# A change to a kernel

A Trainium2 kernel in raw Bass. Each change is traced through the code before it is run; then its result is given, and at the end why.

## The inputs

From the reference program:

~~~python
D_MODEL = 1024
BATCH = 1
SEQ = 256
DEPTH = 2
N_META = 16
D_FF = 2816
NORM_EPS = 1e-6
RET_HEADS = 4
RET_DK = 128
RET_DV = 128
RET_CHUNK = 128
GDN_HEADS = 4
GDN_DK = 128
GDN_DV = 128
GDN_CONV = 4
GDN_CHUNK = 64
GDN_QKV = 2 * GDN_HEADS * GDN_DK + GDN_HEADS * GDN_DV
SWA_HEADS = 8
SWA_KV_HEADS = 2
SWA_DH = 64
SWA_WINDOW = 128
SB_HEADS = 8
SB_DH = 64
ATT_BLOCK = 128
AB_WIDTHS = (RET_HEADS * RET_DK, RET_HEADS * RET_DK, RET_HEADS * RET_DV, RET_HEADS * RET_DV,
             GDN_QKV, GDN_HEADS * GDN_DV, GDN_HEADS, GDN_HEADS)
AB_IN = 2 * RET_HEADS * RET_DK + 2 * RET_HEADS * RET_DV + GDN_QKV + GDN_HEADS * GDN_DV + 2 * GDN_HEADS
AB_OUT = RET_HEADS * RET_DV + GDN_HEADS * GDN_DV
CD_WIDTHS = (SWA_HEADS * SWA_DH, SWA_KV_HEADS * SWA_DH, SWA_KV_HEADS * SWA_DH,
             SB_HEADS * SB_DH, SB_HEADS * SB_DH, SB_HEADS * SB_DH)
CD_IN = SWA_HEADS * SWA_DH + 2 * SWA_KV_HEADS * SWA_DH + 3 * SB_HEADS * SB_DH
_drawn_inputs = setup_inputs
def setup_inputs(seed: int = 0) -> dict:
    key = jax.random.key(seed)
    ks = jax.random.split(key, 16)
    f32 = jnp.float32
    n_even = (DEPTH + 1) // 2
    n_odd = DEPTH // 2
    def dense(k, shape, fan_in):
        return jax.random.normal(k, shape, f32) * fan_in ** -0.5
    x = jax.random.normal(ks[0], (BATCH, SEQ, D_MODEL), f32)
    meta_tokens = jax.random.normal(ks[1], (N_META, D_MODEL), f32)
    norm_gains = 1.0 + 0.01 * jax.random.normal(ks[2], (DEPTH, 6, D_MODEL), f32)
    ffn_w_gate = dense(ks[3], (DEPTH, 2, D_MODEL, D_FF), D_MODEL)
    ffn_w_up = dense(ks[4], (DEPTH, 2, D_MODEL, D_FF), D_MODEL)
    ffn_w_down = dense(ks[5], (DEPTH, 2, D_FF, D_MODEL), D_FF)
    ab_w_in = dense(ks[6], (n_even, D_MODEL, AB_IN), D_MODEL)
    ab_conv_w = dense(ks[7], (n_even, GDN_CONV, GDN_QKV), GDN_CONV)
    ab_a_log = jnp.log(jax.random.uniform(ks[8], (n_even, GDN_HEADS), f32, 1.0, 16.0))
    dt = jnp.exp(jax.random.uniform(ks[9], (n_even, GDN_HEADS), f32, math.log(1e-3), math.log(1e-1)))
    ab_dt_bias = dt + jnp.log(-jnp.expm1(-dt))
    ab_out_norm = 1.0 + 0.01 * jax.random.normal(ks[10], (n_even, GDN_DV), f32)
    ab_w_out = dense(ks[11], (n_even, AB_OUT, D_MODEL), AB_OUT)
    cd_w_in = dense(ks[12], (n_odd, D_MODEL, CD_IN), D_MODEL)
    cd_sinks = jax.random.normal(ks[13], (n_odd, SWA_HEADS), f32)
    cd_w_out = dense(ks[14], (n_odd, CD_OUT, D_MODEL), CD_OUT)
    return {"x": x, "meta_tokens": meta_tokens, "norm_gains": norm_gains,
            "ffn_w_gate": ffn_w_gate, "ffn_w_up": ffn_w_up, "ffn_w_down": ffn_w_down,
            "ab_w_in": ab_w_in, "ab_conv_w": ab_conv_w, "ab_a_log": ab_a_log, "ab_dt_bias": ab_dt_bias,
            "ab_out_norm": ab_out_norm, "ab_w_out": ab_w_out,
            "cd_w_in": cd_w_in, "cd_sinks": cd_sinks, "cd_w_out": cd_w_out}
def setup_inputs(seed=0):
    import zlib
    import numpy as np
    out = dict(_drawn_inputs(seed))
    spreads = {}
    factors = {'ab_out_norm': 8.0, 'cd_sinks': 8.0}
    for name, (base, spread) in spreads.items():
        noise = np.random.default_rng([zlib.crc32(name.encode()), seed]).standard_normal(out[name].shape)
        drawn = base * np.exp(spread * noise) if base else spread * noise
        out[name] = __import__('jax').numpy.asarray(drawn.astype(out[name].dtype))
    for name, factor in factors.items():
        out[name] = (out[name] * factor).astype(out[name].dtype)
    return out
~~~

## The kernel

This version passes the check below. Parts that the changes do not touch are left out, as marked.

~~~python
from contextlib import ExitStack
import concourse.bass as bass
from concourse import mybir
import numpy as np
F32 = mybir.dt.float32
F32R = mybir.dt.float32r
ALU = mybir.AluOpType
ACT = mybir.ActivationFunctionType
AX = mybir.AxisListType
P = 128
N_META = 16
SEQ = 256
T = N_META + SEQ
D = 1024
KD = D // P
FF = 2816
KF = FF // P
EPS = 1e-6
CB = 256
KH = KF // 2
RAW = KH * CB
NRAW = 4
NW = 2
NPAIR = FF // CB
NBLK = D // CB
BANK = 512
LN_HALF = float(np.log(0.5))
LN_QSCALE = float(-0.5 * np.log(128.0))
EXP_SET = "natural_log_exp_and_others"
SILU_SET = "silu_and_others"
AB_IN = 4104
CD_IN = 2304
AB_CHUNKS = AB_IN // CB
CD_CHUNKS = CD_IN // CB
# ... lines 35 to 38 left out
TP = 2 * P + TAIL
# ... lines 40 to 44 left out
HS, DH = 8, 64
# ... lines 46 to 49 left out
HS, DH = 8, 64
# ... lines 51 to 54 left out
HS, DH = 8, 64
# ... lines 56 to 90 left out
class Steps:
    def __init__(self, engine, sem):
        self.engine, self.sem, self.n, self.loop = engine, sem, 0, 0
    def done(self, ins):
        ins.then_inc(self.sem, 1)
        self.n += 1
        self.engine.wait_ge(self.sem, self.n + self.loop)
    def enter(self, i, steps):
        self.loop, self.until = i * steps, self.n + steps
    def leave(self, steps, count):
        assert self.n == self.until
        self.n += steps * (count - 1)
        self.loop = 0
def build(nc, a, c, out):
# ... lines 105 to 108 left out
    def sb(name, free, dtype=F32, parts=P):
        size = 4
        for n in free:
            size *= n
        t = at(name, [parts, *free], dtype, place[0])
        place[0] += size + (-size) % 64
        return t
    def sem(name):
        return ctx.enter_context(nc.semaphore(name))
    with ctx:
        raw = sb("raw", [NRAW, RAW])
        w_hi = sb("w_hi", [NW, RAW], F32R)
        w_lo = sb("w_lo", [NW, RAW], F32R)
        hT = sb("hT", [KD, T])
        yT = sb("yT", [KD, T])
        u_hi = sb("u_hi", [KD, T], F32R)
        u_lo = sb("u_lo", [KD, T], F32R)
        ss = sb("ss", [T])
        lnv = sb("lnv", [T])
        rstd = sb("rstd", [2, T])
        ident = sb("ident", [P])
        ones = sb("ones", [P])
        gains = sb("gains", [12 * KD])
# ... lines 132 to 134 left out
        convw = sb("convw", [4 * 12])
        w_ba = sb("w_ba", [KD, 2 * HG])
        dt4 = sb("dt4", [HG])
        alog4 = sb("alog4", [HG])
        out_norm = sb("out_norm", [1])
        scratch = place[0]
# ... lines 141 to 147 stand in the diff
        x_tok = at("x_tok", [P, 3, D], F32, arena)
        g_tok = at("g_tok", [12 * KD, P], F32, arena + 3 * D * 4)
        o_tok = at("o_tok", [P, 2, D], F32, arena)
        cw_tok = at("cw_tok", [4 * 12, P], F32, arena + 3 * D * 4 + P * 4)
# ... lines 152 to 196 left out
        sbq = sb("sbq", [HS // 2, T])
        sbk = sb("sbk", [HS // 2, T])
        sbv = sb("sbv", [HS // 2, T])
        cq = sb("cq", [HS // 2, TP])
        kdup = sb("kdup", [2, T])
        cv = sb("cv", [T])
        window = sb("window", [3, T])
        before = sb("before", [SBW])
# ... lines 205 to 216 left out
        ps = ctx.enter_context(nc.psum_tensor("ps", [P, 8, BANK], F32))
# ... lines 218 to 220 left out
        s_gT = sem("gains_transposed")
        s_gains = sem("gains_ready")
        s_xT = sem("input_transposed")
        s_raw = [sem(f"raw_loaded_{i}") for i in range(NRAW)]
        s_hi = sem("hi_split")
        s_lo = sem("lo_split")
# ... lines 227 to 238 stand in the diff
        s_ulo = sem("u_lo_ready")
        s_act = sem("act_step")
        s_dve = sem("dve_step")
# ... lines 242 to 244 left out
        s_cwT = sem("conv_weights_transposed")
        s_cwc = sem("conv_weights_copied")
# ... lines 247 to 309 left out
        s_cdc = sem("cd_chunk_copied")
# ... lines 311 to 349 left out
        subs, n, f = [], 0, 0
        for kind, layer in SUBLAYERS:
# ... lines 352 to 355 left out
        def rows(n):
            for kind, b, _, _ in subs:
                if b <= n < b + SIZES[kind]:
                    return KH if kind == "ffn" and n - b >= 2 * NPAIR else KD
        def gain(layer, s, m):
            g = (layer * 6 + s) * KD + m
# ... lines 362 to 367 stand in the diff
            return 4 - 4 * (j % 2)
        XB = 2
        @block.sync
        def _(sp):
            sp.dma_start(ident[:, :], c["c_ident"]).then_inc(s_const, 16)
            sp.dma_start(x_tok[:, 0, :], a["x"][0, 0:P, :]).then_inc(s_in, 16)
            sp.dma_start(x_tok[:, 1, :], a["x"][0, P:2 * P, :]).then_inc(s_in, 16)
            sp.dma_start(x_tok[0:N_META, 2, :], a["meta_tokens"]).then_inc(s_in, 16)
            sp.dma_start(cw_tok[:, :], a["ab_conv_w"][0].rearrange("k (m p) -> (k m) p", p=P)).then_inc(s_in, 16)
            sp.dma_start(g_tok[:, :], a["norm_gains"].rearrange("l s (m p) -> (l s m) p", p=P)).then_inc(s_in, 16)
# ... lines 378 to 381 left out
            for k, (kind, b, layer, f) in enumerate(subs):
# ... lines 383 to 405 left out
                if kind == "ab":
                    w_in = a["ab_w_in"][0].rearrange("(k p) c -> p k c", p=P)
                    w_out = a["ab_w_out"][0].rearrange("(k p) c -> p k c", p=P)
                    for n, c0 in enumerate(AB_ORDER):
                        load(b + n, w_in[:, :, c0:c0 + CB])
                        if n == 4:
                            sp.wait_ge(s_used, NW + b + 1)
                            sp.dma_start(rope[:, :, :], c["c_rope"]).then_inc(s_tab, 16)
                            sp.dma_start(decay[:, :, :], c["c_decay"]).then_inc(s_tab, 16)
                    for blk in range(NBLK):
                        load(b + AB_CHUNKS + blk, w_out[:, :, blk * CB:(blk + 1) * CB])
                if kind == "cd":
                    w_in = a["cd_w_in"][0].rearrange("(k p) c -> p k c", p=P)
                    w_out = a["cd_w_out"][0].rearrange("(k p) c -> p k c", p=P)
                    for n in range(CD_CHUNKS):
# ... lines 421 to 426 stand in the diff
                            for h in range(4):
                                sp.dma_start(sinks2[h * TAIL:(h + 1) * TAIL, :],
                                             a["cd_sinks"][:, 2 * h:2 * h + 2].to_broadcast([TAIL, 2])).then_inc(s_cdtab, 16)
                    for blk in range(NBLK):
                        load(b + CD_CHUNKS + blk, w_out[:, :, blk * CB:(blk + 1) * CB])
            for t in range(2):
                sp.wait_ge(s_oc, 2 * t + 2)
                sp.dma_start(out[0, t * P:(t + 1) * P, :], o_tok[:, t, :]).then_inc(s_out, 16)
# ... lines 435 to 442 stand in the diff
                        pool.memset(t[:, :, T:TP], 0.0).then_inc(s_pads, 1)
# ... lines 444 to 449 stand in the diff
            step = Steps(act, s_act)
            def hi(n, i=0):
                if n >= n_chunks:
                    return
                act.wait_ge(s_raw[n % NRAW], 16 * (n // NRAW + 1) + i * 16)
# ... lines 455 to 489 stand in the diff
                act.activation(u_hi[:, m, :], yT[:, m, :], ACT.Copy).then_inc(s_mhi, 1)
            def out_projection(k, b):
                for blk in range(NBLK):
                    hi(b + blk + 2) if blk < 3 else None
                    y_block(k, blk, b + blk)
            def ab(k, b):
                act.preload_act_table_set(SILU_SET)
                for st in range(AB_CHUNKS + 2):
# ... lines 498 to 500 left out
                    if n in AB_GATES:
                        act.wait_ge(s_used, NW + b + n + 1)
                        to, m = (rg, n - 6) if n < 8 else (gz, n - 8)
# ... lines 504 to 516 left out
                    if n in AB_CONV:
                        act.wait_ge(s_conv, n + 1)
                        to, m = (gq, gk, gv)[n // 2], 2 * (n % 2)
                        act.activation(to[:, m:m + 2, 0:T], cacc[:, n % 2, :, :], ACT.Silu).then_inc(s_csilu, 1)
                    v = st - 12
                    if 0 <= v < 4:
# ... lines 523 to 526 left out
                        act.activation(l2r[:, :, :], l2r[:, :, :], ACT.Exp, scale=-0.5,
                                       bias=LN_QSCALE if v < 2 else 0.0).then_inc(s_l2r, 1)
# ... lines 529 to 560 left out
                for r in range(3):
                    for g, (lo_, hi_) in enumerate(GROUPS):
                        act.wait_ge(s_round, 3 * r + g + 1)
                        for z in range(2):
                            src = blocks(4 * g + z, lo_, hi_) if g < 2 else ps[:, 0, z * P:(z + 1) * P]
                            ins = act.activation(PP[:, z, lo_:hi_, :], src, ACT.Copy)
                        ins.then_inc(s_P, 1)
                for m in range(3):
                    for g, (lo_, hi_) in enumerate(GROUPS[:2]):
                        act.wait_ge(s_w1, 2 * m + g + 1)
                        act.activation(w1[:, lo_:hi_, :], blocks(4 * g, lo_, hi_), ACT.Copy).then_inc(s_w1c, 1)
                for t, (lo_, hi_) in enumerate(GROUPS):
                    act.wait_ge(s_vn, t + 1)
                    act.activation(vnew[:, 0:hi_ - lo_, :], blocks(1, lo_, hi_), ACT.Copy).then_inc(s_vnc, 1)
                    act.wait_ge(s_o, t + 1)
                    act.activation(O[:, lo_:hi_, :], blocks(2, lo_, hi_), ACT.Copy).then_inc(s_oc2, 1)
                act.wait_ge(s_oc2, 3)
                act.activation(PP[:, 0, :, :], O, ACT.Square).then_inc(s_osq, 1)
                act.wait_ge(s_oss, 1)
                step.done(act.activation(r9[:, :], r9[:, :], ACT.Ln, bias=EPS, scale=1.0 / P))
                act.activation(r9[:, :], r9[:, :], ACT.Exp, scale=-0.5).then_inc(s_ort, 1)
# ... lines 582 to 606 stand in the diff
                for t in range(3):
                    act.activation(sbv_tok[:, t, :], ps[:, 5 + t, :], ACT.Copy).then_inc(s_vTc, 1)
                def stick_scores(x):
# ... lines 610 to 612 left out
                    act.activation(zs[:, :, :], ps[:, 0:4, 0:SBW], ACT.Copy, scale=DH ** -0.5).then_inc(s_zc, 1)
# ... lines 614 to 616 left out
                    act.activation(sp1[:, :, :], sp1[:, :, :], ACT.Ln, bias=1.0).then_inc(s_sp, 1)
# ... lines 618 to 623 left out
                for u in range(UNITS):
                    n, keys = unit_shape(u)
                    act.wait_ge(s_wm, u + 1)
                    for m in range(n):
                        act.activation(unit_probs(u)[:, m, :], unit_probs(u)[:, m, :], ACT.Exp,
                                       bias=wmx[:, u % 2, 0, m:m + 1], accum_out=wmx[:, u % 2, 2, m:m + 1])
# ... lines 630 to 642 left out
                    src = ps[:, 6 + u % 2, :]
# ... lines 644 to 651 left out
                act.activation(u_hi[:, 0:4, :], yT[:, 0:4, :], ACT.Copy).then_inc(s_mhi, 1)
# ... lines 653 to 656 left out
                act.wait_ge(s_soc, 2)
                act.activation(u_hi[:, 4:8, :], yT[:, 4:8, :], ACT.Copy).then_inc(s_mhi, 1)
# ... lines 659 to 685 stand in the diff
                else:
                    cd(k, b)
                post_norm(k, kind)
        @block.vector
        def _(dve):
# ... lines 691 to 696 stand in the diff
                dve.wait_ge(s_hi, n + 1 + i * 4)
# ... lines 698 to 715 stand in the diff
                    dve.tensor_tensor(ss[:, :], y_sq[:, q % 2, 0, :], y_sq[:, q % 2, 1, :], ALU.add).then_inc(s_ss, 1)
# ... lines 717 to 722 stand in the diff
                for m in range(KD + 1):
                    if m < KD:
                        dve.scalar_tensor_tensor(yT[:, m, :], hT[:, m, :], gain(layer, norm_of(k), m), rstd[:, 1, :],
                                                 ALU.mult, ALU.mult).then_inc(s_u32, 1)
                    if m:
# ... lines 728 to 743 stand in the diff
                dve.tensor_tensor(u_lo[:, m, :], yT[:, m, :], u_hi[:, m, :].bitcast(F32), ALU.subtract).then_inc(s_mlo, 1)
            def out_projection(k, b):
                for blk in range(NBLK):
                    lo(b + blk + 2) if blk < 3 else None
                    add_squares(k, blk)
            def conv(n):
                for m in range(2):
                    src, tile_ = ps[:, 2 * (n % 2) + m, :], 2 * n + m
# ... lines 752 to 762 left out
            def ab(k, b):
                for st in range(AB_CHUNKS + 2):
# ... lines 765 to 780 left out
                    if n in AB_ROT:
# ... lines 782 to 784 left out
                        to, m = (rq, rk)[(n - 10) // 2], 2 * (n % 2)
# ... lines 786 to 878 left out
                for r in range(1, 4):
                    for g, (lo_, hi_) in enumerate(GROUPS):
                        dve.wait_ge(s_round, 3 * r + g + 1)
                        for z in range(2):
                            src = blocks(4 * g + 2 + z, lo_, hi_) if g < 2 else ps[:, 2, z * P:(z + 1) * P].unsqueeze(1)
# ... lines 884 to 916 left out
                dve.tensor_reduce(r9[:, :], PP[:, 0, :, :], AX.X, ALU.add).then_inc(s_oss, 1)
                dve.wait_ge(s_ort, 1)
                dve.tensor_tensor(O, O, over(r9[:, :], [P, 9, P]), ALU.mult).then_inc(s_on, 1)
                dve.wait_ge(s_ot, 1)
                for t, (c0, n) in enumerate(TOK):
                    src = blocks(4 + t, 0, 4) if t < 2 else \
                        ps[:, 6, 0:P].rearrange("p (h t) -> p h t", t=TAIL)[:, :, 0:n]
                    ins = dve.scalar_tensor_tensor(yT[:, 4:8, c0:c0 + n], src, out_norm[:, :], gz[:, :, c0:c0 + n],
                                                   ALU.mult, ALU.mult)
                ins.then_inc(s_m32, 1)
# ... lines 927 to 934 stand in the diff
                for u in range(UNITS):
                    n, keys = unit_shape(u)
                    t = (0, 1, 1, 2)[u]
                    sink = (sinks8[:, 0, :], sinks8[:, 1, 0:4], sinks8[:, 1, 4:8], sinks2[:, :])[u]
                    neg_max, sink_exp, total, sink_arg = (wmx[:, u % 2, z, 0:n] for z in range(4))
                    dve.wait_ge(s_ws, u + 1)
                    if u >= 2:
                        dve.wait_ge(s_wt, u - 1)
                    for m0, src in unit_scores(u):
                        w = src.shape[1]
                        ins = dve.scalar_tensor_tensor(unit_probs(u)[:, m0:m0 + w, :], src, DH ** -0.5,
                                                       window[:, t:t + 1, 0:keys].to_broadcast([P, w, keys]),
                                                       ALU.mult, ALU.add)
                    step.done(ins)
                    step.done(dve.tensor_reduce(neg_max, unit_probs(u), AX.X, ALU.max))
                    step.done(dve.tensor_tensor(neg_max, neg_max, sink, ALU.max))
                    step.done(dve.tensor_tensor(sink_arg, sink, neg_max, ALU.subtract))
                    dve.tensor_scalar(neg_max, neg_max, -1.0, None, ALU.mult).then_inc(s_wm, 1)
                    dve.wait_ge(s_we, u + 1)
                    step.done(dve.tensor_tensor(total, total, sink_exp, ALU.add))
                    step.done(dve.reciprocal(total, total))
                    dve.tensor_tensor(unit_probs(u), unit_probs(u), over(total, [P, n, keys]), ALU.mult).then_inc(s_wp, 1)
                split_lo(2)
                for x in range(2):
                    dve.wait_ge(s_zc, x + 1)
                    step.done(dve.tensor_scalar(lb[:, :, :], zs[:, :, :], 0.0, None, ALU.min))
                    dve.wait_ge(s_sp, x + 1)
                    step.done(dve.tensor_tensor(lb[:, :, :], lb[:, :, :], sp1[:, :, :], ALU.subtract))
                    step.done(dve.tensor_tensor(lm[:, :, :], lb[:, :, :], zs[:, :, :], ALU.subtract))
                    valid = before[:, :].unsqueeze(1).to_broadcast([P, 4, SBW])
                    dve.tensor_tensor(lm[:, :, :], lm[:, :, :], valid, ALU.mult).then_inc(s_lm, 1)
                    dve.wait_ge(s_cum, x + 1)
                    dve.tensor_tensor(zs[:, :, :], lb[:, :, :], ps[:, 4:8, 0:SBW], ALU.add).then_inc(s_aw, 1)
                    dve.wait_ge(s_ae, x + 1)
# ... lines 969 to 1010 stand in the diff
                    dve.tensor_copy(o_tok[:, t, g * BANK:(g + 1) * BANK], ps[:, 2 + 2 * t + g, :]).then_inc(s_oc, 1)
# ... lines 1012 to 1018 stand in the diff
                        if ready and m == 0:
                            ready(kk)
                        w = slice(kk * CB + m * P, kk * CB + m * P + P)
                        wh, wl = w_hi[:, n % NW, w], w_lo[:, n % NW, w]
                        o = ps[:, bank + m, 0:T]
# ... lines 1024 to 1042 stand in the diff
            def out_projection(b, half0):
                for blk in range(NBLK):
# ... lines 1045 to 1062 stand in the diff
                                o = ps[h * TAIL:h * TAIL + w, 7, 8 * t:8 * t + 8]
# ... lines 1064 to 1069 stand in the diff
                            pe.wait_ge(s_rot, n - 11)
                        for m in range(2):
                            ins = mm(ps[:, 4 + m, 0:T], swap[:, :], qraw[:, m, :])
# ... lines 1073 to 1215 left out
                    ins.then_inc(s_o, 1)
                pe.wait_ge(s_on, 1)
                for q in range(9):
# ... lines 1219 to 1229 stand in the diff
                for t, (k0, _) in enumerate(SB_TILES):
                    for m in range(4):
                        ins = pe.transpose(ps[:, 5 + t, m * P:(m + 1) * P], sbv[:, m, k0:k0 + P], ident[:, :])
                ins.then_inc(s_vT, 1)
                pe.wait_ge(s_cdpad, 1)
                def half(s):
                    return slice(s * DH, (s + 1) * DH)
                def window_scores(u):
                    if u:
                        pe.wait_ge(s_wm, u)
                    for h in range(HS):
                        s_, t_ = h % 2, h // 2
                        q, kk = cq[half(s_), t_, :], kdup[half(s_), h // 4, :]
# ... lines 1243 to 1250 left out
                for u in range(UNITS):
# ... lines 1252 to 1256 left out
                    for m in range(n):
                        src = unit_probs(u)[:, m, :]
# ... lines 1259 to 1270 left out
                    for h in range(HS):
                        s_, t_, g_ = h % 2, h // 2, slice(h // 4 * DH, h // 4 * DH + DH)
# ... lines 1273 to 1295 left out
                for x in range(2):
# ... lines 1297 to 1309 left out
                    for h in range(4 * x, 4 * x + 4):
                        for j, (k0, q0) in enumerate(SB_TILES):
                            ins = mm(ps[half(h % 2), 4 + h // 2 % 2, q0:T], sbv_tok[:, j, h * DH:(h + 1) * DH],
                                     zs[:, h % 4, offs[j]:offs[j] + T - q0], j == 0, j == 2)
                    ins.then_inc(s_so, 1)
# ... lines 1315 to 1336 stand in the diff
                    pair(b, f, NPAIR - 2)
                    pair(b, f, NPAIR - 1)
                    for blk in range(NBLK):
                        for half in range(2):
# ... lines 1341 to 1351 stand in the diff
                    pe.wait_ge(s_h, KD // 2 * len(subs) + 2 * g + 2)
                    for m in range(4):
                        src = hT[:, 4 * g + m, N_META + t * P:N_META + (t + 1) * P]
                        ins = pe.transpose(ps[:, 2 + 2 * t + g, m * P:(m + 1) * P], src, ident[:, :])
# ... lines 1356 to 1369 left out
~~~

## The check

Each version is built for the chip and then run in the instruction-level simulator with its race detector on. The run must end, and the outputs must be finite and agree with the reference within bounds. A version can fail by a data race, a semaphore race, a deadlock, NaN or inf, wrong values, a read of memory that it has not written, or a refusal by the build. The simulator fills memory that was never written with NaN and refuses most reads of bytes that still belong to an earlier tile.

## Change 1, to the kernel above

~~~diff
--- before.py
+++ after.py
@@ -141,7 +141,7 @@
         gates = sb("gates", [2, 2, T])
         prod = sb("prod", [2, 2, T])
         y_sq = sb("y_sq", [2, 2, T])
-        h_sq = sb("h_sq", [2, 2, T])
+        h_sq = sb("h_sq", [KD // 2, 2, T])
         arena = place[0]
         hid_hi = at("hid_hi", [P, KF, T], F32R, arena)
         hid_lo = at("hid_lo", [P, KF, T], F32R, arena + KF * T * 4)
@@ -227,12 +227,19 @@
         s_used = sem("chunk_used")
         s_silu = sem("silu_ready")
         s_hid = sem("hidden_ready")
+        s_prod = sem("hidden_product_ready")
+        s_hhi = sem("hidden_hi_ready")
+        s_gs = sem("gate_scaled")
+        s_ytile = sem("last_output_tile_but_one")
+        s_ysq0 = sem("first_tile_squared")
         s_ysq = sem("y_squared")
         s_ss = sem("y_squares_added")
         s_ysum = sem("y_sum_ready")
         s_h = sem("h_group_ready")
         s_hsq = sem("h_squared")
+        s_hadd = sem("h_squares_added")
         s_hsum = sem("h_squares_summed")
+        s_pool = sem("pool_step")
         s_rstd = sem("rstd_ready")
         s_u32 = sem("u32_ready")
         s_uhi = sem("u_hi_ready")
@@ -362,6 +369,10 @@
             return gains[:, g:g + 1]
         def norm_of(k):
             return 2 * (k % 3)
+        def sum_bank(kind):
+            return 7 if kind == "cd" else 1
+        def rstd_two(slot):
+            return rstd[:, slot:slot + 1, :].to_broadcast([P, 2, T])
         def two(b):
             return ps[:, b:b + 2, 0:T]
         def pair_banks(j):
@@ -421,6 +432,7 @@
                         load(b + n, w_in[:, :, n * CB:(n + 1) * CB])
                         if n == 4:
                             sp.wait_ge(s_used, NW + b + 1)
+                            sp.wait_ge(s_hsum, k + 1)
                             sp.dma_start(window[:, :, :], c["c_window"]).then_inc(s_cdtab, 16)
                             sp.dma_start(before[:, :], c["c_before"]).then_inc(s_cdtab, 16)
                             sp.dma_start(sinks8[:, 1, :], a["cd_sinks"].to_broadcast([P, HS])).then_inc(s_cdtab, 16)
@@ -435,8 +447,14 @@
             sp.wait_ge(s_out, 32)
         @block.gpsimd
         def _(pool):
+            step = Steps(pool, s_pool)
             pool.memset(ones[:, :], 1.0).then_inc(s_ones, 1)
-            for kind, b, _, _ in subs:
+            for k, (kind, b, _, _) in enumerate(subs):
+                if kind != "ab":
+                    for g in range(1, KD // 2):
+                        pool.wait_ge(s_hsq, KD // 2 * k + g + 1)
+                        step.done(pool.tensor_tensor(h_sq[:, 0, :, :], h_sq[:, 0, :, :], h_sq[:, g, :, :], ALU.add))
+                    pool.tensor_tensor(h_sq[:, 0, 0, :], h_sq[:, 0, 0, :], h_sq[:, 0, 1, :], ALU.add).then_inc(s_hadd, 1)
                 if kind == "ab":
                     pool.wait_ge(s_used, NW + b + 1)
                     for t in (gq, gk, gv):
@@ -444,6 +462,7 @@
                     pool.memset(ba[:, :, :], 0.0).then_inc(s_pads, 1)
                 if kind == "cd":
                     pool.wait_ge(s_used, NW + b + 1)
+                    pool.wait_ge(s_hsum, k + 1)
                     pool.memset(cq[:, :, T:TP], 0.0).then_inc(s_cdpad, 1)
         @block.scalar
         def _(act):
@@ -455,35 +474,51 @@
                 act.wait_ge(s_used, n + 1 + i * 4)
                 act.activation(w_hi[:, n % NW, 0:rows(n) * CB], raw[:, n % NRAW, 0:rows(n) * CB], ACT.Copy)\
                     .then_inc(s_hi, 1)
-            def silu(b, f, j, i=0):
-                act.wait_ge(s_used, NW + b + 2 * j + 1 + i * 4)
-                act.wait_ge(s_hid, NPAIR * f + j + 1 + i * 2)
-                act.activation(gates[:, j % 2, :, :], two(pair_banks(j)), ACT.Silu).then_inc(s_silu, 1)
+            def silu(f, j, i=0):
+                act.wait_ge(s_gs, NPAIR * f + j + 1 + i * 2)
+                act.activation(gates[:, j % 2, :, :], gates[:, j % 2, :, :], ACT.Silu).then_inc(s_silu, 1)
+            def hidden_hi(f, j, i=0):
+                act.wait_ge(s_prod, 2 + NPAIR * f + j + 1 + i * 2)
+                act.activation(hid_hi[:, bass.ds(i * 4 + 2 * j, 2), :], prod[:, j % 2, :, :], ACT.Copy).then_inc(s_hhi, 1)
             def y_block(k, blk, n):
-                q = NBLK * k + blk
-                act.wait_ge(s_used, NW + n + 1)
-                act.activation(yT[:, 2 * blk:2 * blk + 2, :], two(2 * blk), ACT.Copy)
+                q, layer = NBLK * k + blk, subs[k][2]
                 if q >= 2:
                     act.wait_ge(s_ss, q - 1)
-                act.activation(y_sq[:, q % 2, :, :], two(2 * blk), ACT.Square).then_inc(s_ysq, 1)
-            def inverse_root(slot, log_scale):
-                step.done(act.activation(lnv[:, :], ps[:, slot, 0:T], ACT.Ln, bias=EPS, scale=1.0 / D))
+                last = blk == NBLK - 1
+                if last:
+                    act.wait_ge(s_ytile, k + 1)
+                    act.activation(y_sq[:, q % 2, 0, :], ps[:, 2 * blk, 0:T], ACT.Square).then_inc(s_ysq0, 1)
+                    act.activation(yT[:, 2 * blk, :], ps[:, 2 * blk, 0:T], ACT.Copy,
+                                   scale=gain(layer, norm_of(k) + 1, 2 * blk))
+                act.wait_ge(s_used, NW + n + 1)
+                if last:
+                    act.activation(y_sq[:, q % 2, 1, :], ps[:, 2 * blk + 1, 0:T], ACT.Square).then_inc(s_ysq, 1)
+                else:
+                    act.activation(y_sq[:, q % 2, :, :], two(2 * blk), ACT.Square).then_inc(s_ysq, 1)
+                for m in range(2 * blk + last, 2 * blk + 2):
+                    act.activation(yT[:, m, :], ps[:, m, 0:T], ACT.Copy, scale=gain(layer, norm_of(k) + 1, m))
+            def inverse_root(slot, bank, log_scale):
+                step.done(act.activation(lnv[:, :], ps[:, bank, 0:T], ACT.Ln, bias=EPS, scale=1.0 / D))
                 act.activation(rstd[:, slot, :], lnv[:, :], ACT.Exp, bias=log_scale, scale=-0.5).then_inc(s_rstd, 1)
             def post_norm(k, kind):
                 act.wait_ge(s_ysum, k + 1)
-                inverse_root(0, LN_HALF if kind == "ffn" else 0.0)
-            def pre_norm(k):
+                inverse_root(0, 0, LN_HALF if kind == "ffn" else 0.0)
+            def pre_norm(k, kind, layer, b):
                 for g in range(KD // 2):
-                    q = KD // 2 * k + g
-                    act.wait_ge(s_h, q + 1)
-                    if q >= 2:
-                        act.wait_ge(s_hsum, q - 1)
-                    act.activation(h_sq[:, q % 2, :, :], hT[:, 2 * g:2 * g + 2, :], ACT.Square).then_inc(s_hsq, 1)
-                act.wait_ge(s_hsum, KD // 2 * (k + 1))
-                inverse_root(1, 0.0)
-                for m in range(KD):
-                    act.wait_ge(s_u32, KD * k + m + 1)
-                    act.activation(u_hi[:, m, :], yT[:, m, :], ACT.Copy).then_inc(s_uhi, 1)
+                    act.wait_ge(s_h, KD // 2 * k + g + 1)
+                    if kind != "ab":
+                        for m in (2 * g, 2 * g + 1):
+                            act.activation(u_hi[:, m, :], hT[:, m, :], ACT.Copy, scale=gain(layer, norm_of(k), m))\
+                                .then_inc(s_uhi, 1)
+                    act.activation(h_sq[:, g, :, :], hT[:, 2 * g:2 * g + 2, :], ACT.Square).then_inc(s_hsq, 1)
+                if kind != "ab":
+                    hi(b + 1)
+                act.wait_ge(s_hsum, k + 1)
+                inverse_root(1, sum_bank(kind), 0.0)
+                if kind == "ab":
+                    for m in range(KD):
+                        act.wait_ge(s_u32, m + 1)
+                        act.activation(u_hi[:, m, :], yT[:, m, :], ACT.Copy).then_inc(s_uhi, 1)
             def split_hi(half):
                 act.wait_ge(s_m32, half + 1)
                 m = slice(4 * (half % 2), 4 * (half % 2) + 4)
@@ -582,25 +617,8 @@
                 split_hi(1)
                 out_projection(k, b + AB_CHUNKS)
             def cd(k, b):
-                for st in range(CD_CHUNKS + 1):
+                for st in range(1, CD_CHUNKS + 1):
                     hi(b + st + 1)
-                    n = st - 1
-                    if n < 0:
-                        continue
-                    act.wait_ge(s_used, NW + b + n + 1)
-                    bank = 2 * (n % 2)
-                    if n < 2:
-                        ins = act.activation(cq[:, 2 * n:2 * n + 2, 0:T], two(bank), ACT.Copy)
-                    elif n == 2:
-                        for head in range(2):
-                            for half in range(2):
-                                act.activation(kdup[half * DH:(half + 1) * DH, head, :],
-                                               ps[head * DH:(head + 1) * DH, bank, 0:T], ACT.Copy)
-                        ins = act.activation(cv[:, :], ps[:, bank + 1, 0:T], ACT.Copy)
-                    else:
-                        to, m = (sbq, sbk, sbv)[(n - 3) // 2], 2 * ((n - 3) % 2)
-                        ins = act.activation(to[:, m:m + 2, :], two(bank), ACT.Copy)
-                    ins.then_inc(s_cdc, 1)
                 act.wait_ge(s_vT, 1)
                 act.activation(cv_tok[:, 0:2, :], ps[:, 4, 0:2 * P].rearrange("p (t c) -> p t c", c=P), ACT.Copy)
                 act.activation(cv_tok[0:16, 2, :], ps[0:16, 4, 2 * P:3 * P], ACT.Copy)
@@ -659,27 +677,30 @@
                 out_projection(k, b + CD_CHUNKS)
             act.preload_act_table_set(EXP_SET)
             hi(0)
+            act.wait_ge(s_gains, 1)
             for k, (kind, b, layer, f) in enumerate(subs):
-                pre_norm(k)
+                pre_norm(k, kind, layer, b)
                 if kind == "ffn":
                     act.preload_act_table_set(SILU_SET)
-                    hi(b + 1)
                     hi(b + 2)
+                    silu(f, 0)
                     with act.Fori(0, (NPAIR - 3) // 2) as i:
                         for s in (1, 2):
                             hi(b + 2 * s + 1, i)
-                            silu(b, f, s - 1, i)
+                            hidden_hi(f, s - 1, i)
                             hi(b + 2 * s + 2, i)
+                            silu(f, s, i)
                     for s in range(NPAIR - 2, NPAIR + NBLK):
                         hi(b + 2 * s + 1)
                         if s <= NPAIR:
-                            silu(b, f, s - 1)
-                            if s == NPAIR:
-                                act.preload_act_table_set(EXP_SET)
+                            hidden_hi(f, s - 1)
                         else:
-                            blk = s - NPAIR - 1
-                            y_block(k, blk, b + 2 * s - 1)
+                            y_block(k, s - NPAIR - 1, b + 2 * s - 1)
                         hi(b + 2 * s + 2)
+                        if s < NPAIR:
+                            silu(f, s)
+                        if s == NPAIR - 1:
+                            act.preload_act_table_set(EXP_SET)
                     y_block(k, NBLK - 1, b + SIZES[kind] - 1)
                 elif kind == "ab":
                     ab(k, b)
@@ -691,6 +712,7 @@
             step = Steps(dve, s_dve)
             dve.sem_inc(s_lo, NRAW)
             dve.sem_inc(s_hid, 2)
+            dve.sem_inc(s_prod, 2)
             def lo(n, i=0):
                 if n >= n_chunks:
                     return
@@ -698,18 +720,24 @@
                 src, dst = raw[:, n % NRAW, 0:rows(n) * CB], w_lo[:, n % NW, 0:rows(n) * CB]
                 dve.tensor_tensor(dst, src, w_hi[:, n % NW, 0:rows(n) * CB].bitcast(F32), ALU.subtract)\
                     .then_inc(s_lo, 1)
-            def hidden(b, f, j, i=0):
+            def scale_gate(b, f, j, i=0):
+                dve.wait_ge(s_used, NW + b + 2 * j + 1 + i * 4)
+                dve.wait_ge(s_prod, NPAIR * f + j + 1 + i * 2)
+                dve.tensor_tensor(gates[:, j % 2, :, :], two(pair_banks(j)), rstd_two(1), ALU.mult).then_inc(s_gs, 1)
+            def product(b, f, j, i=0):
                 dve.wait_ge(s_used, NW + b + 2 * j + 2 + i * 4)
                 dve.wait_ge(s_silu, NPAIR * f + j + 1 + i * 2)
                 dve.wait_ge(s_hid, NPAIR * f + j + 1 + i * 2)
                 step.done(dve.tensor_tensor(prod[:, j % 2, :, :], gates[:, j % 2, :, :], two(pair_banks(j) + 2), ALU.mult))
+                dve.tensor_tensor(prod[:, j % 2, :, :], prod[:, j % 2, :, :], rstd_two(1), ALU.mult).then_inc(s_prod, 1)
+            def hidden_lo(f, j, i=0):
+                dve.wait_ge(s_hhi, NPAIR * f + j + 1 + i * 2)
                 to = bass.ds(i * 4 + 2 * j, 2)
-                step.done(dve.tensor_copy(hid_hi[:, to, :], prod[:, j % 2, :, :]))
                 dve.tensor_tensor(hid_lo[:, to, :], prod[:, j % 2, :, :], hid_hi[:, to, :].bitcast(F32), ALU.subtract)\
                     .then_inc(s_hid, 1)
             def add_squares(k, blk):
                 q = NBLK * k + blk
-                dve.wait_ge(s_ysq, q + 1)
+                dve.wait_ge(s_ysq0, k + 1) if blk == NBLK - 1 else dve.wait_ge(s_ysq, q + 1)
                 if blk == 0:
                     if k:
                         dve.wait_ge(s_ysum, k)
@@ -717,6 +745,7 @@
                 else:
                     dve.wait_ge(s_ss, q)
                     step.done(dve.tensor_tensor(ss[:, :], ss[:, :], y_sq[:, q % 2, 0, :], ALU.add))
+                    dve.wait_ge(s_ysq, q + 1)
                     dve.tensor_tensor(ss[:, :], ss[:, :], y_sq[:, q % 2, 1, :], ALU.add).then_inc(s_ss, 1)
             def normed_input(k, layer):
                 dve.wait_ge(s_rstd, 2 * k + 1)
@@ -728,16 +757,25 @@
                         dve.wait_ge(s_uhi, KD * k + m)
                         dve.tensor_tensor(u_lo[:, m - 1, :], yT[:, m - 1, :], u_hi[:, m - 1, :].bitcast(F32),
                                           ALU.subtract).then_inc(s_ulo, 1)
-            def update_h(k, layer):
-                dve.wait_ge(s_rstd, 2 * k + 2)
-                for g in range(KD // 2):
-                    for m in (2 * g, 2 * g + 1):
-                        ins = dve.scalar_tensor_tensor(yT[:, m, :], yT[:, m, :], gain(layer, norm_of(k) + 1, m),
-                                                       rstd[:, 0, :], ALU.mult, ALU.mult)
-                        if m % 2:
-                            step.done(ins)
-                    dve.tensor_tensor(hT[:, 2 * g:2 * g + 2, :], hT[:, 2 * g:2 * g + 2, :], yT[:, 2 * g:2 * g + 2, :],
-                                      ALU.add).then_inc(s_h, 1)
+            def update_h(g):
+                m = slice(2 * g, 2 * g + 2)
+                step.done(dve.tensor_tensor(yT[:, m, :], yT[:, m, :], rstd_two(0), ALU.mult))
+                dve.tensor_tensor(hT[:, m, :], hT[:, m, :], yT[:, m, :], ALU.add).then_inc(s_h, 1)
+            def input_lo(k, layer, g):
+                for m in (2 * g, 2 * g + 1):
+                    dve.wait_ge(s_uhi, KD * k + m + 1)
+                    dve.scalar_tensor_tensor(u_lo[:, m, :], hT[:, m, :], gain(layer, norm_of(k), m),
+                                             u_hi[:, m, :].bitcast(F32), ALU.mult, ALU.subtract).then_inc(s_ulo, 1)
+            def make_input(k, kind, layer):
+                if k:
+                    dve.wait_ge(s_rstd, 2 * k)
+                for g in range(KD // 2 + 1):
+                    if k and g < KD // 2:
+                        update_h(g)
+                    if g and kind in ("ffn", "cd"):
+                        input_lo(k, layer, g - 1)
+                if kind == "ab":
+                    normed_input(k, layer)
             def split_lo(half):
                 dve.wait_ge(s_mhi, half + 1)
                 m = slice(4 * (half % 2), 4 * (half % 2) + 4)
@@ -927,8 +965,25 @@
                 split_lo(1)
                 out_projection(k, b + AB_CHUNKS)
             def cd(k, b):
-                for st in range(CD_CHUNKS + 1):
+                dve.wait_ge(s_rstd, 2 * k + 1)
+                for st in range(1, CD_CHUNKS + 1):
                     lo(b + st + 1)
+                    n = st - 1
+                    dve.wait_ge(s_used, NW + b + n + 1)
+                    bank = 2 * (n % 2)
+                    if n < 2:
+                        ins = dve.tensor_tensor(cq[:, 2 * n:2 * n + 2, 0:T], two(bank), rstd_two(1), ALU.mult)
+                    elif n == 2:
+                        for head in range(2):
+                            src = slice(head * DH, (head + 1) * DH)
+                            for half in range(2):
+                                dve.tensor_tensor(kdup[half * DH:(half + 1) * DH, head, :], ps[src, bank, 0:T],
+                                                  rstd[src, 1, :], ALU.mult)
+                        ins = dve.tensor_tensor(cv[:, :], ps[:, bank + 1, 0:T], rstd[:, 1, :], ALU.mult)
+                    else:
+                        to, m = (sbq, sbk, sbv)[(n - 3) // 2], 2 * ((n - 3) % 2)
+                        ins = dve.tensor_tensor(to[:, m:m + 2, :], two(bank), rstd_two(1), ALU.mult)
+                    ins.then_inc(s_cdc, 1)
                 dve.wait_ge(s_cdtab, 16 * 7)
                 step.done(dve.tensor_copy(sinks8[:, 0, :].rearrange("p (s a) -> p s a", s=2),
                                           sinks8[:, 1, :].rearrange("p (a s) -> p s a", s=2)))
@@ -969,42 +1024,51 @@
                     dve.tensor_tensor(zs[:, :, :], zs[:, :, :], valid, ALU.mult).then_inc(s_am, 1)
                 split_lo(3)
                 out_projection(k, b + CD_CHUNKS)
+            dve.wait_ge(s_gT, 1)
+            dve.tensor_copy(gains[:, :], ps[:, 0, 0:12 * KD]).then_inc(s_gains, 1)
+            dve.wait_ge(s_cwT, 1)
+            dve.tensor_copy(convw[:, :], ps[:, 1, 0:4 * 12]).then_inc(s_cwc, 1)
+            dve.wait_ge(s_gains, 1)
             for g in range(2):
                 dve.wait_ge(s_xT, 3 * g + 3)
                 for t, (n, c0) in enumerate(((P, N_META), (P, N_META + P), (N_META, 0))):
                     src = ps[:, XB + 2 * t + g, 0:4 * n].rearrange("p (m t) -> p m t", m=4)
                     ins = dve.tensor_copy(hT[:, 4 * g:4 * g + 4, c0:c0 + n], src)
                 ins.then_inc(s_h, 2)
-            dve.wait_ge(s_gT, 1)
-            step.done(dve.tensor_copy(gains[:, :], ps[:, 0, 0:12 * KD]))
-            dve.wait_ge(s_cwT, 1)
-            dve.tensor_copy(convw[:, :], ps[:, 1, 0:4 * 12]).then_inc(s_cwc, 1)
             lo(0)
             for k, (kind, b, layer, f) in enumerate(subs):
-                normed_input(k, layer)
+                make_input(k, kind, layer)
                 if kind == "ffn":
                     lo(b + 1)
                     lo(b + 2)
+                    dve.wait_ge(s_rstd, 2 * k + 1)
+                    scale_gate(b, f, 0)
                     with dve.Fori(0, (NPAIR - 3) // 2) as i:
-                        step.enter(i, 4)
+                        step.enter(i, 2)
                         for s in (1, 2):
                             lo(b + 2 * s + 1, i)
-                            hidden(b, f, s - 1, i)
+                            product(b, f, s - 1, i)
                             lo(b + 2 * s + 2, i)
-                    step.leave(4, (NPAIR - 3) // 2)
+                            scale_gate(b, f, s, i)
+                            hidden_lo(f, s - 1, i)
+                    step.leave(2, (NPAIR - 3) // 2)
                     for s in range(NPAIR - 2, NPAIR + NBLK):
                         lo(b + 2 * s + 1)
                         if s <= NPAIR:
-                            hidden(b, f, s - 1)
+                            product(b, f, s - 1)
                         else:
                             add_squares(k, s - NPAIR - 1)
                         lo(b + 2 * s + 2)
+                        if s < NPAIR:
+                            scale_gate(b, f, s)
+                        if s <= NPAIR:
+                            hidden_lo(f, s - 1)
                     add_squares(k, NBLK - 1)
                 elif kind == "ab":
                     ab(k, b)
                 else:
                     cd(k, b)
-                update_h(k, layer)
+            make_input(len(subs), "none", 0)
             for t in range(2):
                 for g in range(2):
                     dve.wait_ge(s_oT, 2 * t + g + 1)
@@ -1012,7 +1076,7 @@
         @block.tensor
         def _(pe):
             pe.sem_inc(s_used, NW)
-            def tiles(n, bank, rhs_hi, rhs_lo, i=0, first=True, last=True, ready=None):
+            def tiles(n, bank, rhs_hi, rhs_lo, i=0, first=True, last=True, ready=None, final=False):
                 pe.wait_ge(s_lo, NRAW + n + 1 + i * 4)
                 for m in range(2):
                     for kk in range(rows(n)):
@@ -1024,19 +1088,42 @@
                         pe.matmul(o, wh, rhs_hi[:, kk, :], start=first and kk == 0, stop=False)
                         pe.matmul(o, wh, rhs_lo[:, kk, :], start=False, stop=False)
                         ins = pe.matmul(o, wl, rhs_hi[:, kk, :], start=False, stop=last and kk == rows(n) - 1)
+                    if final and m == 0:
+                        ins.then_inc(s_ytile, 1)
                 ins.then_inc(s_used, 1)
-            def pair(b, f, j, i=0, ready=None):
-                pe.wait_ge(s_hid, NPAIR * f + j + 1 + i * 2)
-                tiles(b + 2 * j, pair_banks(j), u_hi, u_lo, i, ready=ready)
+            def first_tiles(k, n, bank):
+                pe.wait_ge(s_lo, NRAW + n + 1)
+                for g in range(KD // 2 + 1):
+                    for lo_pass, g_ in ((False, g), (True, g - 1)):
+                        if not 0 <= g_ < KD // 2:
+                            continue
+                        for kk in (2 * g_, 2 * g_ + 1):
+                            pe.wait_ge(s_ulo if lo_pass else s_uhi, KD * k + kk + 1)
+                            for m in range(2):
+                                w = slice(kk * CB + m * P, kk * CB + m * P + P)
+                                wh, wl = w_hi[:, n % NW, w], w_lo[:, n % NW, w]
+                                o = ps[:, bank + m, 0:T]
+                                if lo_pass:
+                                    ins = pe.matmul(o, wh, u_lo[:, kk, :], start=False, stop=kk == KD - 1,
+                                                    skip_group_check=True)
+                                else:
+                                    pe.matmul(o, wh, u_hi[:, kk, :], start=kk == 0, stop=False, skip_group_check=True)
+                                    pe.matmul(o, wl, u_hi[:, kk, :], start=False, stop=False, skip_group_check=True)
+                ins.then_inc(s_used, 1)
+            def pair(b, f, j, i=0):
+                pe.wait_ge(s_prod, NPAIR * f + j + 1 + i * 2)
+                tiles(b + 2 * j, pair_banks(j), u_hi, u_lo, i)
                 tiles(b + 2 * j + 1, pair_banks(j) + 2, u_hi, u_lo, i)
-            def pre_norm_sum(k):
-                for g in range(KD // 2):
-                    q = KD // 2 * k + g
-                    pe.wait_ge(s_hsq, q + 1)
-                    for m in range(2):
-                        ins = pe.matmul(ps[:, 1, 0:T], ones[:, :], h_sq[:, q % 2, m, :],
-                                        start=g == 0 and m == 0, stop=g == KD // 2 - 1 and m == 1)
-                    ins.then_inc(s_hsum, 1)
+            def pre_norm_sum(k, kind):
+                o = ps[:, sum_bank(kind), 0:T]
+                if kind != "ab":
+                    pe.wait_ge(s_hadd, sum(s_[0] != "ab" for s_ in subs[:k + 1]))
+                    ins = pe.matmul(o, ones[:, :], h_sq[:, 0, 0, :], start=True, stop=True)
+                else:
+                    for m in range(KD):
+                        pe.wait_ge(s_hsq, KD // 2 * k + m // 2 + 1)
+                        ins = pe.matmul(o, ones[:, :], h_sq[:, m // 2, m % 2, :], start=m == 0, stop=m == KD - 1)
+                ins.then_inc(s_hsum, 1)
             def post_norm_sum(k):
                 pe.wait_ge(s_ss, NBLK * (k + 1))
                 pe.matmul(ps[:, 0, 0:T], ones[:, :], ss[:, :], start=True, stop=True).then_inc(s_ysum, 1)
@@ -1045,18 +1132,18 @@
                     def ready(kk):
                         if kk % 4 == 0:
                             pe.wait_ge(s_mlo, half0 + kk // 4 + 1)
-                    tiles(b + blk, 2 * blk, u_hi, u_lo, ready=ready if blk == 0 else None)
+                    tiles(b + blk, 2 * blk, u_hi, u_lo, ready=ready if blk == 0 else None, final=blk == NBLK - 1)
             def mm(o, lhsT, rhs, start=True, stop=True):
                 return pe.matmul(o, lhsT, rhs, start=start, stop=stop, skip_group_check=True)
-            def ab(k, b, ready):
+            def ab(k, b):
                 for n in range(AB_CHUNKS):
                     if n >= 2:
                         if n - 2 in AB_CONV:
                             pe.wait_ge(s_conv, n - 1)
                         else:
                             pe.wait_ge(s_evac, n - 7)
-                    tiles(b + n, 2 * (n % 2), u_hi, u_lo, ready=ready if n == 0 else None)
                     if n == 0:
+                        first_tiles(k, b, 0)
                         pe.wait_ge(s_const, 16 * 8)
                         for t, (c0, w) in enumerate(TOK):
                             for h in range(HG if t == 2 else 1):
@@ -1064,6 +1151,8 @@
                                 for kk in range(KD):
                                     ins = mm(o, yT[:, kk, c0:c0 + w], w_ba[:, kk, :], kk == 0, kk == KD - 1)
                         ins.then_inc(s_ba, 1)
+                    else:
+                        tiles(b + n, 2 * (n % 2), u_hi, u_lo)
                     if n - 1 in AB_ROT:
                         pe.wait_ge(s_evac, n - 6)
                         if n > 11:
@@ -1219,11 +1308,15 @@
                     ins = pe.transpose(ps[:, 4 + q // 4, q % 4 * P:(q % 4 + 1) * P], O[:, q, :], ident[:, :])
                 ins.then_inc(s_ot, 1)
                 out_projection(b + AB_CHUNKS, 0)
-            def cd(k, b, ready):
+            def cd(k, b):
                 for n in range(CD_CHUNKS):
                     if n >= 2:
                         pe.wait_ge(s_cdc, n - 1)
-                    tiles(b + n, 2 * (n % 2), u_hi, u_lo, ready=ready if n == 0 else None)
+                    if n == 0:
+                        first_tiles(k, b, 0)
+                        pre_norm_sum(k, "cd")
+                    else:
+                        tiles(b + n, 2 * (n % 2), u_hi, u_lo)
                 pe.wait_ge(s_cdc, CD_CHUNKS)
                 for t, (c0, n) in enumerate(TOK):
                     pe.transpose(ps[0:n, 4, t * P:(t + 1) * P], cv[:, c0:c0 + n], ident[:, :])
@@ -1315,22 +1408,24 @@
                 out_projection(b + CD_CHUNKS, 2)
             pe.wait_ge(s_const, 16)
             pe.wait_ge(s_in, 80)
+            pe.transpose(ps[:, 0, 0:12 * KD], g_tok[:, :], ident[0:12 * KD, 0:12 * KD]).then_inc(s_gT, 1)
+            pe.transpose(ps[:, 1, 0:4 * 12], cw_tok[:, :], ident[0:4 * 12, 0:4 * 12]).then_inc(s_cwT, 1)
             for g in range(2):
                 for t, n in enumerate((P, P, N_META)):
                     for m in range(4):
                         src = x_tok[0:n, t, (4 * g + m) * P:(4 * g + m + 1) * P]
                         ins = pe.transpose(ps[:, XB + 2 * t + g, m * n:(m + 1) * n], src, ident[0:n, 0:n])
                     ins.then_inc(s_xT, 1)
-            pe.transpose(ps[:, 0, 0:12 * KD], g_tok[:, :], ident[0:12 * KD, 0:12 * KD]).then_inc(s_gT, 1)
-            pe.transpose(ps[:, 1, 0:4 * 12], cw_tok[:, :], ident[0:4 * 12, 0:4 * 12]).then_inc(s_cwT, 1)
             pe.wait_ge(s_ones, 1)
             pe.wait_ge(s_cwc, 1)
+            pe.wait_ge(s_h, KD // 2)
             for k, (kind, b, layer, f) in enumerate(subs):
-                pre_norm_sum(k)
-                def ready(kk):
-                    pe.wait_ge(s_ulo, KD * k + kk + 1)
                 if kind == "ffn":
-                    pair(b, f, 0, ready=ready)
+                    pe.wait_ge(s_prod, NPAIR * f + 1)
+                    first_tiles(k, b, pair_banks(0))
+                    pre_norm_sum(k, kind)
+                    tiles(b + 1, pair_banks(0) + 2, u_hi, u_lo)
+                    pe.wait_ge(s_rstd, 2 * k + 1)
                     with pe.Fori(0, (NPAIR - 3) // 2) as i:
                         pair(b, f, 1, i)
                         pair(b, f, 2, i)
@@ -1341,11 +1436,12 @@
                             pe.wait_ge(s_hid, 2 + NPAIR * f + NPAIR - 1 + half)
                             h = slice(half * KH, (half + 1) * KH)
                             tiles(b + 2 * NPAIR + 2 * blk + half, 2 * blk, hid_hi[:, h, :], hid_lo[:, h, :],
-                                  first=half == 0, last=half == 1)
+                                  first=half == 0, last=half == 1, final=blk == NBLK - 1 and half == 1)
                 elif kind == "ab":
-                    ab(k, b, ready)
+                    pre_norm_sum(k, kind)
+                    ab(k, b)
                 else:
-                    cd(k, b, ready)
+                    cd(k, b)
                 post_norm_sum(k)
             for t in range(2):
                 for g in range(2):
~~~

### Trace

1. Inventory, in diff order.
 - `h_sq` grows from [2,2,T] to [4,2,T], +4352 bytes per partition; the arena behind it moves.
 - New semaphores: `s_prod`, `s_hhi`, `s_gs`, `s_ytile`, `s_ysq0`, `s_hadd`, `s_pool`. New helpers: `sum_bank` (bank 7 for cd, else 1) and `rstd_two`.
 - SP and Pool gain `s_hsum` waits in cd; Pool adds up `h_sq` for kinds other than ab.
 - ACT: `silu`/`hidden_hi`, `y_block`, `pre_norm` (with `hi(b + 1)`), cd evacuation removed, loop from st=1.
 - DVE: `scale_gate`, `product`, `hidden_lo`, `update_h(g)`, `input_lo`, `make_input`, cd evacuation added with the loop from st=1, start-up reordered, main loop.
 - PE: `tiles(final)`, `first_tiles`, `pair` on `s_prod`, `pre_norm_sum`, start-up order.

2. Space. The printed fixed part is raw 45056, w_hi and w_lo 45056 together, four [8,T] tiles 34816, and about 6.4 KB of small tiles, so about 131 KB. With gates, prod, y_sq (4352 each), h_sq 8704 and hid_hi/hid_lo 47872 it reaches about 201 KB. The usable part is about 208 KiB (212992 bytes), as the Trainium skill's SBUF page gives it. A few hidden small tables fit in the gap. The ab and cd layouts are left out in part.

3. Start-up. PE writes bank 0 (`s_gT`), bank 1 (`s_cwT`), then banks 2 to 7. DVE copies bank 0, then 1, then the x banks after `s_xT` 3 and 6. ACT does `act.wait_ge(s_gains, 1)` before it uses a gain. PE's `pe.wait_ge(s_h, KD // 2)` needs 4, and DVE gives 2+2. Every new read has a writer in front.

4. Pool sum. For k=0, g=1..3 waits for `s_hsq` 2, 3, 4, each add is followed by `step.done`, and the last add raises `s_hadd`. PE waits for counts 1, 2, ... over non-ab sublayers. Could ACT overwrite `h_sq` of sublayer k early? It waits for `s_hsum` k+1 inside `pre_norm`, which follows `s_hadd`. `tensor_tensor` on Pool has only SBUF operands, so the bar on PSUM does not touch it.

5. Feed-forward handshakes. `s_prod` starts at 2. `scale_gate(j)` waits for 11f+j+1; after product j-2 the value is 2+11f+j-1, the same number. `pair(j)` waits for the same count, so its banks are free. `product(j)` waits for `s_hid` 11f+j+1, so `hidden_lo(j-2)` has released `prod[j%2]`. `hidden_hi` waits for 2+11f+j+1. One `step.done` per product, two per trip, agrees with `step.enter(i, 2)`.

6. PSUM in ffn. `pair_banks(0)`=4: `first_tiles` uses 4 and 5, the sum bank 1, chunk b+1 banks 6 and 7. Pair 1 takes banks 0 to 3; does it meet ACT's read of bank 1? `pe.wait_ge(s_rstd, 2 * k + 1)` stands before the loop and answers that. In the last y block PE writes bank 7 while ACT reads bank 6, after `s_ytile` k+1: different banks.

7. ACT `y_block`. `s_ysq` now comes before the Copy to yT, except for the first tile of the last block, whose Copy comes between `s_ysq0` and `s_ysq`. `update_h` reads yT only after `s_rstd` 2k, raised by a later ACT instruction on a strict FIFO engine that itself follows `s_ysum`. The post-norm sum in bank 0 follows all squares, and the Copy of blk 0 precedes the squares of blk 1.

8. Weight chunks on ACT. hi(n) must be issued once for each n. Ffn has 30 chunks: its tail ends with s=14, `hi(b+30)`, which is the next b. For cd, `pre_norm` gives hi(b+1), the loop st=1..9 gives b+2..b+10, and `out_projection` with base b+9 gives b+11, b+12, b+13. Complete.

9. Weight chunks on DVE. Same list for lo(n). In ffn `lo(b + 1)` and `lo(b + 2)` stand in the main loop. For cd the main loop calls `make_input(k, kind, layer)` and then `cd(k, b)`. `make_input` contains `update_h`, `input_lo`, `normed_input` and no lo. `cd` begins `dve.wait_ge(s_rstd, 2 * k + 1)` and `for st in range(1, CD_CHUNKS + 1): lo(b + st + 1)`, so its first is lo(b+2). The old loop began at st=0 and gave lo(b+1). Does the previous sublayer give it? An ffn before it ends at `lo(b_prev + 2*14 + 2)` = lo(b), and an `out_projection` ends at lo(base+4) = lo(b) as well. So lo(b+1) of cd is issued by nobody.

10. First effect. After lo(b), `s_lo` is NRAW+b+1. PE's `tiles(b+1)` waits for NRAW+b+2. lo(b+2) needs `s_hi` ≥ b+3; ACT's hi(b+2) needs `s_used` ≥ b+3, that is chunk b used, which `first_tiles` gives. lo(b+2) then raises `s_lo` to NRAW+b+2, and PE reads `w_lo[(b+1)%2]`, still the low part of chunk b-1: finite, initialised, wrong low-order terms. No unordered access appears, since lo(b+3) into that slot follows hi(b+3), which waits for chunk b+1 used.

11. Does it stall in cd? Every later tiles(n) now needs lo(n+1). Loop st: lo(b+st+1) brings `s_lo` to NRAW+b+st+1, and DVE then waits for chunk b+st-1, which needs NRAW+b+st. Satisfied. In the projection, lo(b+13) gives NRAW+b+13, enough for chunk b+12. cd completes.

12. Following ffn, base B. `first_tiles` waits for NRAW+B+1 while lo(B) gave only NRAW+B; lo(B+1) supplies it, because ACT's `hi(b + 1)` stands before its `s_hsum` wait. In the pair loop `product(s-1)` needs NRAW+B+2s, and lo(B+2s+1) has given NRAW+B+2s+1. It proceeds.

13. Last chunk of the whole kernel, n = n_chunks-1. `tiles` waits for `s_lo` ≥ NRAW+n_chunks. DVE presets NRAW and issues n_chunks-1 lo's; calls with n ≥ n_chunks hit `if n >= n_chunks: return` and increment nothing. The value stops at NRAW+n_chunks-1. PE never starts the tile, `s_ytile` and the last `s_used` never arrive, ACT waits in the last `y_block`, DVE waits for `s_ysq0`, SP for `s_oc`.

14. Remaining places. The cd writes of DVE wait for `s_rstd` and so for `s_hsum`; kdup's inputs share start partitions. `s_u32` now counts only ab, and there is one ab block, so `m + 1` agrees.

15. Weighing. The missing lo(b+1) first spoils low-order products in cd without any report, and then leaves `s_lo` one short on every schedule, so no output is ever delivered. The forecast is a hang at the last weight chunk.

Verdict before the run: it deadlocks (chance of passing: 3 in 100).

### Result

The version deadlocked.

~~~text
DeadlockException: Deadlock detected!
simulate(): machine quiescent with 46 timeline(s) still parked — deadlock:
  core 0 I-1618: parked on SemWait { wait: SyncWait { sync_type: semaphore, id: 118, ant_name: Some("last_output_tile_but_one"), wait_mode: sem_ge_imm, wait_value: Some(6), wait_reg: None }, receive_overhead_ns: 8 }
  core 0 I-2998: parked on SemWait { wait: SyncWait { sync_type: semaphore, id: 119, ant_name: Some("first_tile_squared"), wait_mode: sem_ge_imm, wait_value: Some(6), wait_reg: None }, receive_overhead_ns: 11 }
  core 0 I-455: parked on SemWait { wait: SyncWait { sync_type: semaphore, id: 135, ant_name: Some("output_copied"), wait_mode: sem_ge_imm, wait_value: Some(2), wait_reg: None }, receive_overhead_ns: 0 }
  core 0 I-9745: parked on SemWait { wait: SyncWait { sync_type: semaphore, id: 111, ant_name: Some("lo_split"), wait_mode: sem_ge_imm, wait_value: Some(157), wait_reg: None }, receive_overhead_ns: 29 }
[cut]
~~~

## Trying a fix

Steps 9 and 13 found it. With 153 chunks, PE's I-9745 waits on `lo_split` for 157 = NRAW + 152 + 1, while DVE stops at 156. I-1618 and I-2998, both for 6, and I-455 follow. `cd` must issue `lo(b + 1)` once. The message is cut afterwards.

~~~diff
--- before.py
+++ after.py
@@ -966,4 +966,5 @@
                 out_projection(k, b + AB_CHUNKS)
             def cd(k, b):
+                lo(b + 1)
                 dve.wait_ge(s_rstd, 2 * k + 1)
                 for st in range(1, CD_CHUNKS + 1):
~~~

The call makes `s_lo` reach 157 and gives chunk b+1 its own low part. It waits only for `hi(b + 1)`, which ACT issues before its `s_hsum` wait and only after chunk b-1 is used, so neither a circular wait nor an overwrite follows. No space or step count changes. The failing run came as far as the last chunk, which speaks for the other handshakes; a value error or a race reported only at the end remains possible. Chance of passing: 90 in 100.

The patched version passed the check.

The run confirms that the one added call cures the fault: the last chunk is released and the outputs agree with the reference. It adds no more order than the split itself needs, and keeps the whole change. ACT's loop in `cd` lost its first call as well, `hi(b + 1)`, but `pre_norm` makes that one. The run does not isolate the stale low part of chunk b+1 from the count, and the patched version was not run on a chip.

## Why change 1 failed

The rule comes from the code: `s_lo` is a cumulative count, so it needs one `lo` for each chunk, and a missed one is hidden as long as the `lo` of the next chunk can fill its place. Before the change the trip st=0 of the DVE loop in `cd` made that call. The change moved ACT's counterpart into `pre_norm` and gave DVE none. A chip would hang too, since the wait cannot be met; the Trainium skill's page on hangs lists unsatisfiable semaphore waits as a cause.

The trace in hindsight. Steps 9 and 13 decided it, and both hold: the first finds that nobody issues `lo(b+1)` of cd, the second that the count ends one short.

The failing run bears out steps 11 and 12, since it got through cd and parked at the last chunk. The stale product of step 10 follows from the code, but no run measured its size.

Step 2's total rests partly on left-out lines. The patched version, with the same buffers and handshakes, passed the check, which settles the questions closed in steps 3 to 8 and 14 as far as the simulator goes.

To carry over. When a loop over a prefetched stream loses its first trip, list for each engine which call that trip made and where it went. If one engine's call is missing, follow the cumulative count to the last chunk, where no later increment can stand in for it.
